# A change to a kernel

A Trainium2 kernel in raw Bass. Each change is traced through the code before it is run; then its result is given, and at the end why.

## The inputs

From the reference program:

~~~python
D_MODEL = 1024
BATCH = 1
SEQ = 512
DEPTH = 1
GRID_W = 64
CTX_LEN = 256
N_HEADS = 8
N_KV_HEADS = 2
HEAD_DIM = 64
WINDOW = 128
BLOCK = 128
ROPE_BASE = 10000.0
M_HEADS = 4
M_DIM = 128
CHUNK = 128
CONV_W = 3
ATT_WIDTH = N_HEADS * HEAD_DIM
KV_WIDTH = N_KV_HEADS * HEAD_DIM
M_WIDTH = M_HEADS * M_DIM
MIX_WIDTH = ATT_WIDTH + M_WIDTH
IN_SPLITS = (ATT_WIDTH, KV_WIDTH, KV_WIDTH, M_WIDTH, M_WIDTH, M_WIDTH, M_WIDTH, 4 * M_HEADS)
IN_COLS = sum(IN_SPLITS)
N_EXPERTS = 16
EXPERT_FF = 512
CAPACITY = 2
EPS = 1e-6
NEG = -1e30
f32 = jnp.float32
DEPTH_2 = 2
A_HEADS = 8
IDX_HEADS = 4
IDX_DIM = 64
TOPK_MAX = 256
B_HEADS = 4
B_VDIM = 2 * HEAD_DIM
D_A = A_HEADS * HEAD_DIM
D_B = B_HEADS * B_VDIM
FFN_HIDDEN = -(-8 * D_MODEL // (3 * 256)) * 256
ROPE_THETA = 10000.0
DENSE_Q_BLOCK = 128
SPARSE_Q_BLOCK = 32
POS_OFFSET_MAX = 4096
D_IN = sum(IN_WIDTHS)
_drawn_inputs = setup_inputs
def setup_inputs(seed=0):
    out = dict(first_inputs(seed))
    for name, value in second_inputs(seed + 1).items():
        if name != "x":
            out[name + "_2"] = value
    return out
def setup_inputs(seed=0):
    import zlib
    import numpy as np
    out = dict(_drawn_inputs(seed))
    spreads = {}
    factors = {'norm1_w': 6.505,
     'norm2_w': 5.445,
     'q_norm_w': 8.0,
     'k_norm_w': 8.0,
     'sink': 8.0,
     'mlstm_norm_w': 5.97,
     'a_q_norm_2': 8.0,
     'a_k_norm_2': 8.0,
     'idx_k_norm_2': 5.566,
     'b_q_norm_2': 5.604,
     'b_k_norm_2': 6.222,
     'b_subln_2': 12.657,
     'ffn_norm_2': 2.829}
    for name, (base, spread) in spreads.items():
        noise = np.random.default_rng([zlib.crc32(name.encode()), seed]).standard_normal(out[name].shape)
        drawn = base * np.exp(spread * noise) if base else spread * noise
        out[name] = __import__('jax').numpy.asarray(drawn.astype(out[name].dtype))
    for name, factor in factors.items():
        out[name] = (out[name] * factor).astype(out[name].dtype)
    return out
~~~

## The kernel

This version passes the check below. Parts that the changes do not touch are left out, as marked.

~~~python
import numpy as np
import concourse.bass as bass
from concourse import mybir
from contextlib import ExitStack
F32 = mybir.dt.float32
F32R = mybir.dt.float32r
I32 = mybir.dt.int32
ALU = mybir.AluOpType
ACT = mybir.ActivationFunctionType
X = mybir.AxisListType.X
NEG = -1e30
EPS = 1e-6
# ... lines 13 to 56 left out
    def up(self, ins, *events):
        self.n += 1
        ins.then_inc(self.sem, 1)
        for e in events:
            if self.counted:
                assert self.at[e] >= self.n, e
            else:
                self.at[e] = self.n
        return (self.sem, self.n)
# ... lines 66 to 78 left out
    def wait_ge(self, sem, value):
        if self.met.get(sem.name, 0) < value:
            self.e.wait_ge(sem, value)
            self.met[sem.name] = value
class Banks:
    def __init__(self, T, first=0, n=8, shared=None):
        self.T, self.i, self.first, self.n = T, 0, first, n
# ... lines 86 to 110 left out
def body(nc, d, out, ctx):
# ... lines 112 to 115 left out
    PS = ctx.enter_context(nc.psum_tensor("PS", [128, 4096], F32))
# ... lines 117 to 139 left out
    XROWS = nc.dram_tensor("rows_dram", (512, 1024), F32, kind="Internal").ap()
# ... lines 141 to 186 left out
        after, gain, twos, needs, freed = None, None, False, None, None
# ... lines 188 to 199 left out
    def plan(w, per, ncols, split, wide=False, pad=None, own=None, pool=False, at=None, place=None):
        first = len(seq)
        for k0 in range(0, w.shape[0] // 128, per):
# ... lines 203 to 207 left out
            elif at is not None:
# ... lines 209 to 222 left out
            if split:
                m = 1024 if pad else m
                if own:
                    hi, lo = own
                else:
                    hi, lo = (x[:, 0:m] for x in take_half(q))
                q.fhi, q.flo = hi, lo
                q.hi = hi.rearrange("p (k n) -> p k n", k=q.kc)
                q.lo = lo.rearrange("p (k n) -> p k n", k=q.kc)
# ... lines 232 to 271 left out
        def __init__(self, at, after, until, slot=None):
# ... lines 273 to 288 left out
        first, place.last = place.slot is None, j
# ... lines 290 to 301 left out
            J["dn", g - 1] = [both(d["w_down"], g - 1, 128 * k, 1) for k in range(4)]
    nslot[0] = min(ring[0:NRAW] if ring[0].slot == 0 else [x for x in ring if x.slot < NRAW], key=lambda x: x.last).slot
    PARTS = ((0, 4), (4, 8), (8, 12), (12, 16), (16, 22))
    LAST_PART = len(PARTS) - 1
    PLAIN, GROUPS = 2, 11
    LOADED = {1: (2, 3), 2: (5, 4), 3: (7, 6), 4: (8, 9, 10)}
# ... lines 308 to 313 stand in the diff
    class Built:
        def __init__(self, l):
            self.used = ("built", l)
    def plan_ffn(l):
        w, wo = d["w_ffn_in_2"][l], d["w_ffn_out_2"][l]
        J["ffi", l] = [(plan(w[:, 256 * c:256 * c + 256], 4, 256, True), plan(w[:, 2816 + 256 * c:3072 + 256 * c], 4, 256, True))
                       for c in range(PLAIN)]
        plain_end = J["ffi", l][-1][1][1]
        first_over = True
        for f, (c0, c1) in enumerate(PARTS):
            for c in LOADED.get(f, ()):
# ... lines 325 to 337 left out
                form = lambda c, s: (lo, ("form", l, c, s))
                total = lambda c, s: (total_made, (l, c, s))
                raws[0].freed = lambda c=c: [form(c, UP_B), total(c, T_3)]
                raws[1].freed = lambda c=c: [form(c, T_1)]
                raws[2].freed = lambda c=c: [form(c, GATE_A), total(c, T_1), total(c, T_2)]
                raws[3].freed = lambda c=c: [form(c, GATE_B), total(c, T_4)]
            if f == 1:
                half_of[3], ring_of_halves[0] = Built(l), 4
                nhalf[0] += 1
                half_last[3] = nhalf[0]
# ... lines 348 to 354 stand in the diff
                        q.flat = q.raw.flat if q.raw else {T_1: r["up_a"].flat, T_2: T2, T_3: T3, T_4: T4}[s]
                        q.fhi, q.flo = take_half(q)
                        q.hi, q.lo = (x.rearrange("p (k n) -> p k n", k=4) for x in (q.fhi, q.flo))
            J["ffo", l, f] = [plan(wo[128 * c0:128 * c1, 512 * x:512 * x + 512], 2, 512, True) for x in range(2)]
        ring_of_halves[0] = NHL
    ROWS2 = (("idx", 1536, 324), ("bq", 1860, 512), ("bk", 2372, 512), ("bv", 2884, 512), ("aq", 0, 512),
# ... lines 361 to 386 left out
    hi, lo_v, lo_p, zero_p = signal("hi"), signal("lo_v"), signal("lo_p"), signal("zero_p")
    lo = Either(lo_v, lo_p)
    prod, turned = signal("prod"), signal("turned")
# ... lines 390 to 411 left out
    glu_v, glu_a = signal("glu_v"), signal("glu_a")
# ... lines 413 to 563 left out
    def programs(T, V, A, G, Y):
# ... lines 565 to 574 left out
        def act_hi(upto):
            while nxt["hi"] < min(upto, end["hi"]):
# ... lines 577 to 583 left out
                if q.pad:
# ... lines 585 to 588 left out
                    for k in range(8):
                        hi.up(A.e.activation(h[:, k], s[:, k], ACT.Copy, scale=q.gain(k) if q.gain else 1.0), ("k", q.i, k),
                              *([("w", q.i)] if k == 7 else []))
                else:
                    hi.up(A.e.activation(q.fhi, q.flat, ACT.Copy), ("w", q.i))
        def dve_lo(upto):
            while nxt["lo_v"] < min(upto, end["lo_v"]):
# ... lines 596 to 599 left out
                if q.pad:
                    V.wait_ge(*zero_p["lo", q.i])
                    h, l, s = widen(q, q.hi), widen(q, q.lo), widen(q, q.raw)
                    for k in range(8):
                        V.wait_ge(*hi["k", q.i, k])
                        ends = [("w", q.i)] if k == 7 else []
                        if q.gain:
                            lo_v.up(V.e.scalar_tensor_tensor(l[:, k], s[:, k], q.gain(k), h[:, k].bitcast(F32),
                                                             ALU.mult, ALU.subtract), *ends)
                        else:
                            lo_v.up(V.e.tensor_tensor(l[:, k], s[:, k], h[:, k].bitcast(F32), ALU.subtract), *ends)
                else:
                    V.wait_ge(*hi["w", q.i])
                    lo_v.up(V.e.tensor_tensor(q.flo, q.flat, q.fhi.bitcast(F32), ALU.subtract), ("w", q.i))
        def pool_lo(upto):
            while nxt["lo_p"] < min(upto, end["lo_p"]):
# ... lines 616 to 619 left out
                if q.pad:
# ... lines 621 to 623 left out
                    zero_p.up(G.e.tensor_copy(q.hi, zero), ("hi", q.i))
                    zero_p.up(G.e.tensor_copy(q.lo, zero), ("lo", q.i))
                elif q.pool:
                    G.wait_ge(*hi["w", q.i])
                    lo_p.up(G.e.tensor_tensor(q.flo, q.flat, q.fhi.bitcast(F32), ALU.subtract), ("w", q.i))
        def take(i):
            q = seq[i]
            if q.split:
                T.wait_ge(*hi["w", i])
                T.wait_ge(*lo["w", i])
# ... lines 634 to 640 left out
        def pe_rows(key, pieces, lhs, tiles, ncols, operand, emptied, after, between=lambda n: None):
            bs = {t: B.one() for t in tiles}
            per, K = seq[pieces[0]].kc, 8
            for n, i in enumerate(pieces):
                q = take(i)
                for t in tiles:
                    if n == 0:
                        B.clear(bs[t])
                    for k in range(per):
                        operand(per * n + k, t)
                        mm = mm3(ps(bs[t], ncols), lhs(per * n + k, t), (q.hi[:, k, :], q.lo[:, k, :]),
# ... lines 652 to 662 left out
        def pe_cols(key, columns, rhs, N, operand, emptied, after):
            for c, pieces in enumerate(columns):
# ... lines 665 to 667 left out
                for n, i in enumerate(pieces):
                    q = take(i)
                    for j in range(2):
# ... lines 671 to 673 left out
                        for k in range(q.kc):
                            operand(k0 + k)
                            mm = mm3(ps(bs[j], N), (q.hi[:, k, 128 * j:128 * j + 128], q.lo[:, k, 128 * j:128 * j + 128]),
# ... lines 677 to 706 left out
        def dve_norm(nm, dst, src, N, by, shift, R_, TMP, between=lambda s: None):
            for s in range(9):
# ... lines 709 to 716 left out
                if k >= 0 and shift:
                    V.wait_ge(*nhi[nm, k])
                    nlo.up(V.e.scalar_tensor_tensor(dst[1][:, k, :], TMP[:, k % 2, 0:N], shift(k),
                                                      dst[0][:, k, :].bitcast(F32), ALU.add, ALU.subtract), (nm, k))
                elif k >= 0 and k % 2 == 0:
                    V.wait_ge(*nhi[nm, k])
                    nlo.up(V.e.tensor_tensor(dst[1][:, k, :], TMP[:, k % 2, 0:N], dst[0][:, k, :].bitcast(F32),
                                               ALU.subtract), (nm, k))
        def act_norm(nm, dst, N, shift, TMP, between=lambda k: None):
            for k in range(8):
# ... lines 727 to 730 left out
                else:
                    nhi.up(A.e.activation(dst[0][:, k, :], TMP[:, k % 2, 0:N], ACT.Copy), (nm, k))
# ... lines 733 to 749 left out
        def act_rope_rows(r, src):
# ... lines 751 to 753 left out
            if r < 10:
                row_a.up(A.e.activation(rope(r)[3], src, ACT.Copy), (r, "q"))
            else:
                A.wait_ge(*rstd["rows", key[1]])
                row_a.up(A.e.activation(rope(r)[3], src, ACT.Copy, scale=RSTR[:, t:t + 1]), (r, "q"))
# ... lines 759 to 799 left out
        def dve_rope_end(r):
# ... lines 801 to 824 left out
            elif again:
# ... lines 826 to 842 left out
        def rope_copies(E, who, upto):
            while nxt_turn[who] < upto:
                r = nxt_turn[who]
                nxt_turn[who] += 1
                for j, (src, n, dst, name) in enumerate(turns_of(r)):
                    if r < 10:
                        p = ps(PB["turn", name], 128 * n).rearrange("p (g n) -> p g n", g=n)
                        high, low = (dst, dst[64:128]) if name[0] == "q" else dst
                        if who == "a":
                            E.wait_ge(*turned["turn", name])
                            split_a.up(A.e.activation(high, p, ACT.Copy), name)
                        else:
# ... lines 855 to 857 left out
                            copy_v.up(V.e.tensor_tensor(low, p, high.bitcast(F32), ALU.subtract), name)
# ... lines 859 to 865 left out
                    else:
                        copy_a.up(A.e.activation(dst, p, ACT.Copy), name)
# ... lines 868 to 912 left out
        def dve_setup():
# ... lines 914 to 931 left out
            for i in range(2):
# ... lines 933 to 937 left out
                t = set_v.up(V.e.tensor_scalar(kk, kk, MAGIC, None, ALU.subtract))
# ... lines 939 to 948 left out
        def dve_setup_late():
            for l in range(2):
                V.wait_ge(*set_a["lam", l])
                t = set_v.up(V.e.tensor_tensor(LAM[:, 4 * l:4 * l + 1], LAM[:, 4 * l + 2:4 * l + 3],
                                               LAM[:, 4 * l + 3:4 * l + 4], ALU.subtract))
# ... lines 954 to 998 left out
        def act_early():
            for name, k, n, src, dst in COLUMNS:
                if k % 2 == 1:
                    A.wait_ge(*turned[name, k])
                    copy_a.up(A.e.activation(dst[:, k, :], ps(PB[name, k], 128 * n), ACT.Copy), (name, k))
# ... lines 1004 to 1037 left out
        def mod_copy(E, pr):
            q = 0 if E is V else 1
            E.wait_ge(*prod["mod", pr])
            for g in (2 * pr, 2 * pr + 1):
# ... lines 1042 to 1046 left out
                else:
                    copy_a.up(A.e.activation(dst, src, ACT.Copy), ("mod", g, q))
# ... lines 1049 to 1104 left out
        def dve_norms1():
# ... lines 1106 to 1112 left out
            V.wait_ge(*rstd["c1"])
            V.wait_ge(*nlo["x1", 7])
            dve_norm("c1", HC, CT, 256, BY["c1"], SHIFT["c1"], RSC, TMP1, lambda s: dve_lo(q0 + 5 if s == 3 else 0))
            V.wait_ge(*nlo["c1", 7])
        def act_norms1():
# ... lines 1118 to 1123 left out
            A.wait_ge(*nlo["c1", 7])
# ... lines 1125 to 1285 left out
        def pool_proj1():
            G.wait_ge(*nlo["c1", 7])
# ... lines 1288 to 1803 left out
        def act_cells():
# ... lines 1805 to 1810 left out
            c0 = PS[:, 512 * cb:512 * cb + 432].rearrange("p (q c x) -> p q c x", q=3, c=4)
            c1 = PS[:, 512 * cb + 512:512 * cb + 728].rearrange("p (c x) -> p c x", c=6)
# ... lines 1813 to 1859 left out
        def pool_cells():
            pool_lo(J["out"][0][2] + 1)
            G.wait_ge(*turned["blk", ("a1", 3)])
            for k in KEYS:
                n = key_no[k]
                kind, dr, h, c = k
# ... lines 1866 to 1879 left out
        def dve_cells():
# ... lines 1881 to 1893 left out
            c0 = PS[:, 512 * cb:512 * cb + 432].rearrange("p (q c x) -> p q c x", q=3, c=4)
# ... lines 1895 to 2428 left out
        def dve_moe():
# ... lines 2430 to 2472 left out
            for s in range(9):
# ... lines 2474 to 2485 left out
                if s:
                    for n in range(2):
                        high, low = ye(s - 1, n)
                        V.wait_ge(*moe_a["y", s - 1, n])
                        moe_v.up(V.e.scalar_tensor_tensor(low, ps(PB["y", s - 1] + n), GC[:, s - 1:s], high.bitcast(F32),
                                                          ALU.mult, ALU.subtract), ("y", s - 1, n))
# ... lines 2492 to 2509 left out
        def index(l, who):
            for what, i, x in HEADS_BEST:
                n = 128 * (i + 1)
                score = SCO[i - 1]
                if what == "head" and who == "pe":
# ... lines 2515 to 2524 left out
                elif what == "head" and who == "act":
# ... lines 2526 to 2528 left out
                    elif i > 1:
                        A.wait_ge(*idx_v[l, i - 1, x + 2])
                    idx_a.up(A.e.activation(RL[:, x % 2, 0:n], ps(PB["ix", l, i, x], n), ACT.Relu), (l, i, x))
                elif what == "head" and who == "dve":
# ... lines 2533 to 2543 left out
                elif what == "best" and who == "dve":
# ... lines 2545 to 2560 left out
        def pe_ffn_last(n):
# ... lines 2562 to 2564 left out
            elif n == 2:
# ... lines 2566 to 2591 left out
        def pe_row_tile(q, m, t, b, key, i):
            for k in range(2):
                mm = mm3(ps(b), pair(HX1, 2 * m + k, 128 * t, 128 * t + 128), (q.hi[:, k, :], q.lo[:, k, :]),
# ... lines 2595 to 2603 left out
        def act_rows2(l):
# ... lines 2605 to 2620 left out
            for n in ("bq", "bk", "bv"):
                key = (n, l)
                r0_ = rope_no.get((key, 0))
                for m, i in enumerate(J[key]):
                    act_hi(i + 3)
                    if m == 3:
                        for t in range(4):
# ... lines 2628 to 2638 left out
                            else:
                                copy_a.up(A.e.activation(row_value(key, t), ps(PB[key, t]), ACT.Copy,
# ... lines 2641 to 2734 left out
        def pe_between(l):
# ... lines 2736 to 2753 left out
            for g, pieces in enumerate(J["gate", l]):
                bs = [D.one(), D.one()]
                for n, i in enumerate(pieces):
                    q = take(i)
                    for j in range(2):
                        if n == 0:
                            D.clear(bs[j])
                        for k in range(4):
                            mm = mm3(ps(bs[j]), (q.hi[:, k, 128 * j:128 * j + 128], q.lo[:, k, 128 * j:128 * j + 128]),
# ... lines 2763 to 2781 left out
        def pe_up(name, l, c, i, k0, halves, ring):
# ... lines 2783 to 2785 left out
            for j in range(2):
                b = ring.one()
                ring.clear(b)
                for k in range(4):
                    mm = mm3(ps(b), (q.hi[:, k, 128 * j:128 * j + 128], q.lo[:, k, 128 * j:128 * j + 128]),
# ... lines 2791 to 2798 left out
        def act_half_between(l, y):
            if y < GATES0 and y % 4 == 0:
                act_hi(J[SPARSE[y // 16], l][y % 16 // 4] + 3)
            elif GATES0 <= y < GATES0 + 64 and y % 4 == 0:
                z = y - GATES0
                act_hi(J["gate", l][z // 8][z % 8 // 4] + 3)
            elif UPB0 <= y < UPB0 + 16 and y % 4 == 0:
                act_hi(J["upb", l][(y - UPB0) // 4][0] + 3)
        def act_between(l):
            first = rope_no[("aq", l), 0]
            for y in range(UPB0 + 20):
# ... lines 2810 to 2817 left out
                if at:
# ... lines 2819 to 2822 left out
                    elif t % 2:
                        copy_a.up(A.e.activation(row_value(key, t), ps(PB[key, t]), ACT.Copy, scale=RSTR[:, t:t + 1]), (key, t))
# ... lines 2825 to 2901 left out
        def units2(l):
# ... lines 2903 to 2906 left out
            for i in range(4):
                for h in range(4):
                    u = U()
                    u.kind, u.no, u.i, u.h, u.n, u.blk = "b", len(units), i, h, 128 * (i + 1), i
# ... lines 2911 to 2927 left out
            for i in SPARSE_ROWS:
                for h in range(8):
                    u = U()
                    u.kind, u.no, u.i, u.h, u.n, u.blk = "a", len(units), i, h, 128 * (i + 1), 4 + SPARSE_ROWS.index(i)
# ... lines 2932 to 2943 left out
            for u in units:
                ring = PTB2 if u.kind == "b" or u.no % 4 < 2 else PTC2
                u.pt = ring[:, u.no % 2, 0:u.n]
                u.last_head = u.h == (3 if u.kind == "b" else 7)
# ... lines 2948 to 2968 left out
        def act_value_split(l, blk):
# ... lines 2970 to 2974 left out
            split_a.up(A.e.activation(OPH[:, 0:4, sparse_tokens(blk)], value_of(blk), ACT.Copy), ("a2", l, blk))
        def dve_value_split(l, blk):
            c = sparse_tokens(blk)
            V.wait_ge(*split_a["a2", l, blk])
            split_v.up(V.e.tensor_tensor(OPL[:, 0:4, c], value_of(blk), OPH[:, 0:4, c].bitcast(F32), ALU.subtract),
                       ("a2", l, blk))
        def pe_att2(l):
# ... lines 2982 to 2984 left out
            for s in range(len(units) + 4):
                if s < len(units):
                    u = units[s]
                    T.wait_ge(*copied[(u.kind + "q", l), u.i])
                    for t in range(u.i + 1):
                        T.wait_ge(*copied[(u.kind + "k", l), t])
                    for v in u.cs if u.kind == "b" else [] if u.h % 2 else units[s:s + 2]:
                        pe_scores(v, v.name)
                some(dense, 1)
                if 3 <= s < len(units) + 3:
                    u = units[s - 3]
                    T.wait_ge(*(diff_v["mix", l, u.no] if u.kind == "b" else evened[u.name]))
                    pe_weights_turned(u, u.full)
                some(dense, min(parts_at(s) - 1, 1))
                if s >= 4:
# ... lines 3000 to 3005 left out
                    for t in range(u.i + 1):
                        T.wait_ge(*copied[(u.kind + "v", l), t])
                    if u.kind == "b":
                        pe_values(u, u.full)
                    elif u.h % 2:
# ... lines 3011 to 3025 left out
        def soft_free(l, v):
            what, no = v.before.emptied
            return diff_v["mix", l, no] if what == "mixed" else turned["pt", ("u", l, no)]
        def dve_att2(l, index_):
# ... lines 3030 to 3032 left out
            for s in range(len(units) + 5):
# ... lines 3034 to 3038 left out
                if s < len(units):
# ... lines 3040 to 3042 left out
                    if u.kind == "a":
                        V.wait_ge(*(idx_v if u.i else idx_p)["mask", l, u.i])
                    for v in u.cs if u.kind == "b" else [] if u.h % 2 else units[s:s + 2]:
# ... lines 3046 to 3048 left out
                if 2 <= s < len(units) + 2 and units[s - 2].kind == "b":
# ... lines 3050 to 3063 left out
                if 4 <= s < len(units) + 4:
                    u = units[s - 4]
                    if u.last_head and u.kind == "b":
# ... lines 3067 to 3080 left out
                if s >= 5:
                    u = units[s - 5]
                    if u.kind == "b" and u.h == 2:
# ... lines 3084 to 3100 left out
        def act_att2(l):
# ... lines 3102 to 3104 left out
            for s in range(len(units) + 5):
# ... lines 3106 to 3114 left out
                if 18 <= s < len(units) + 2:
                    u = units[s - 2]
                    A.wait_ge(*tidy["over", l, u.no])
                    evened.up(A.e.activation(u.p, u.p, ACT.Copy, scale=u.over), u.name)
# ... lines 3119 to 3128 left out
                if s >= 5:
                    u = units[s - 5]
                    if u.kind == "b" and u.h == 2:
# ... lines 3132 to 3153 left out
        def act_mix(l):
            for c, pieces in enumerate(J["upa", l]):
                act_hi(pieces[0] + 3)
                for m in (2 * c, 2 * c + 1):
                    A.wait_ge(*mix_v["sum", l, m])
                    mix_a.up(A.e.activation(MT[0][:, m, :], gate(m // 2, 0, m % 2), ACT.Copy), ("mt", l, m))
# ... lines 3160 to 3176 left out
        def dve_merged_low(l, m):
            V.wait_ge(*mix_a["mt", l, m])
            mix_v.up(V.e.tensor_tensor(MT[1][:, m, :], gate(m // 2, 0, m % 2), MT[0][:, m, :].bitcast(F32), ALU.subtract),
# ... lines 3180 to 3182 left out
        SLU = in_(FF, 2048, 1024).rearrange("p (i n) -> p i n", i=2)
        U1, U2, U3, C22 = SQ5[:, 0, :], GTE[:, 0, :], SQ5[:, 1, :], GTE[:, 1, :]
        SLU2 = [SLU[:, i, :] for i in range(2)]
        def in_twos(x):
            return x.rearrange("p (j n) -> p j n", j=2)
        def hidden_tile(half, m):
            f = ffn_part(m)
            slot = m - PARTS[f][0]
            return AF[half][slot // 2][:, slot % 2, :]
        def hidden_pair(half, c, i):
            f = ffn_part(2 * c)
            return AF[half][c - PARTS[f][0] // 2][:, :, 256 * i:256 * i + 256]
        def ffn_part(m):
            return next(f for f, (c0, c1) in enumerate(PARTS) if c0 <= m < c1)
# ... lines 3197 to 3203 stand in the diff
            return units[n] if 0 <= n < len(units) else ("none", None, None)
        def out_piece(l, f, n):
            per = len(J["ffo", l, f][0])
            return J["ffo", l, f][n // per][n % per]
        def out_ends(l, f, n):
            per = len(J["ffo", l, f][0])
            return n % per == per - 1, n // per
        def pe_ffn(l):
            for c, both in enumerate(J["ffi", l]):
                bs = [[B.one() for _ in range(2)] for _ in range(2)]
                for x, pieces in enumerate(both):
                    for n, i in enumerate(pieces):
                        q = take(i)
                        for j in range(2):
# ... lines 3218 to 3220 left out
                            for k in range(4):
                                pe_normed(("fn", l), 4 * n + k)
                                mm = mm3(ps(b), (q.hi[:, k, 128 * j:128 * j + 128], q.lo[:, k, 128 * j:128 * j + 128]),
# ... lines 3224 to 3232 left out
                for j in range(2):
                    m = 2 * c + j
                    B.give(bs[j][0], (glu_v, ("gate", l, m)))
                    B.give(bs[j][1], (glu_v, ("up", l, m)))
            for f, (c0, c1) in enumerate(PARTS):
                if f:
                    for c in range(c0 // 2, c1 // 2):
# ... lines 3240 to 3246 stand in the diff
                T.wait_ge(*hi[q.name])
                T.wait_ge(*lo[q.name])
                T.wait_ge(*built_hi[l, 3])
                T.wait_ge(*built_lo[l, 3])
                for j in range(2):
                    for k in range(4):
                        mm = mm3(ps(b)[:, 256 * j:256 * j + 256], (q.hi[:, k, 128 * j:128 * j + 128], q.lo[:, k, 128 * j:128 * j + 128]),
                                 (SIDE[0][:, x, k, :], SIDE[1][:, x, k, :]), k == 0, k == 3)
                prod.up(mm, q.name)
                B.give(b, {GATE_A: (glu_a, ("first", l, c)), T_3: (glu_v, ("u3", l, c)), T_2: (glu_v, ("u2", l, c)),
                           T_1: (glu_v, ("u4", l, c)), GATE_B: (glu_v, ("c11", l, c)), T_4: (glu_v, ("c21", l, c)),
                           UP_B: (glu_v, ("c12", l, c))}[s])
        def pe_ffn_out(l, f):
            key, (c0, c1) = ("ffo", l, f), PARTS[f]
            for x, pieces in enumerate(J["ffo", l, f]):
                bs = [B.one() for _ in range(4)]
                for n, i in enumerate(pieces):
                    q = take(i)
                    for j in range(4):
# ... lines 3266 to 3268 left out
                        for k in range(2):
                            at = c0 + 2 * n + k
                            if f:
                                for half in range(2):
                                    T.wait_ge(*glu_a["hi", l, at // 2, half])
                                    T.wait_ge(*glu_v["lo", l, at // 2, half])
                            else:
                                T.wait_ge(*glu_a["hi", l, at])
                                T.wait_ge(*glu_v["lo", l, at])
                            mm = mm3(ps(bs[j]), (q.hi[:, k, 128 * j:128 * j + 128], q.lo[:, k, 128 * j:128 * j + 128]),
# ... lines 3279 to 3287 left out
        def act_built(l, k):
            A.wait_ge(*built_s[l, k])
            A.wait_ge(*built_n[l, k])
            built_hi.up(A.e.activation(SIDE[0][:, 0, k, :], BUILD[:, 0, :], ACT.Copy))
            built_hi.up(A.e.activation(SIDE[0][:, 1:7, k, :], BUILD[:, 2:8, :], ACT.Copy), (l, k))
        def dve_built(l, k):
# ... lines 3294 to 3297 left out
            for x in range(2):
                m = 4 * x + k
                built_n.up(V.e.scalar_tensor_tensor(BUILD[:, 2 * x:2 * x + 2, :], in_twos(XT[:, m, :]), vc("fn", 8 * l + m),
                                                    in_twos(RST[:, :]), ALU.mult, ALU.mult), (l, k))
        def dve_built_low(l, k):
            V.wait_ge(*built_hi[l, k])
            built_lo.up(V.e.tensor_tensor(SIDE[1][:, 0, k, :], BUILD[:, 0, :], SIDE[0][:, 0, k, :].bitcast(F32), ALU.subtract))
            built_lo.up(V.e.tensor_tensor(SIDE[1][:, 1:7, k, :], BUILD[:, 2:8, :], SIDE[0][:, 1:7, k, :].bitcast(F32),
                                          ALU.subtract), (l, k))
        def pool_built(l, k):
# ... lines 3308 to 3312 left out
            built_s.up(G.e.tensor_tensor(s3, a11, a21, ALU.subtract))
            G.wait_ge(*t)
            t = built_s.up(G.e.tensor_tensor(s2, s1, a11, ALU.subtract))
            G.wait_ge(*t)
            built_s.up(G.e.tensor_tensor(s4, a12, s2, ALU.subtract), (l, k))
        def act_form(l, c, s):
            q = J["form", l, c, s]
# ... lines 3320 to 3327 left out
            hi.up(A.e.activation(q.fhi, q.flat, ACT.Copy), q.name)
        def low_of_form(E, signal_, l, c, s):
            q = J["form", l, c, s]
            E.wait_ge(*hi[q.name])
            signal_.up(E.e.tensor_tensor(q.flo, q.flat, q.fhi.bitcast(F32), ALU.subtract), q.name)
# ... lines 3333 to 3336 left out
        def pool_third(l, c):
            up_b, up_a = raw_of(G, l, c, "up_b"), raw_of(G, l, c, "up_a")
            if c > PLAIN:
                G.wait_ge(*lo["form", l, c - 1, T_3])
                G.wait_ge(*total_p[l, c - 1, T_2])
                if 2 * c == PARTS[ffn_part(2 * c)][0]:
                    G.wait_ge(*glu_v["lo", l, c - 1, 0])
            else:
                G.wait_ge(*prod["w", J["ffi", l][-1][1][1]])
                G.wait_ge(*glu_v["lo", l, 2 * PLAIN - 1])
            total_p.up(G.e.tensor_tensor(T3, up_b, up_a, ALU.subtract), (l, c, T_3))
        def dve_first(l, c):
            up_a, gate_a = raw_of(V, l, c, "up_a"), raw_of(V, l, c, "gate_a")
            V.wait_ge(*total_p[l, c, T_3])
            total_v.up(V.e.tensor_tensor(up_a, up_a, gate_a, ALU.subtract), (l, c, T_1))
        def pool_second(l, c):
            gate_a = raw_of(G, l, c, "gate_a")
            G.wait_ge(*total_p[l, c, T_3])
            if c > PLAIN:
                G.wait_ge(*lo["form", l, c - 1, T_2])
                G.wait_ge(*total_p[l, c - 1, T_4])
            total_p.up(G.e.tensor_tensor(T2, T3, gate_a, ALU.add), (l, c, T_2))
        def pool_fourth(l, c):
            gate_b = raw_of(G, l, c, "gate_b")
            G.wait_ge(*total_p[l, c, T_2])
            if c > PLAIN:
                G.wait_ge(*lo["form", l, c - 1, T_4])
# ... lines 3364 to 3370 stand in the diff
            V.wait_ge(*glu_a["first", l, c])
            V.wait_ge(*glu_v["act", l, c - 1, 0] if c > PLAIN else glu_a["silu", l, 2 * PLAIN - 2])
            t = glu_v.up(V.e.tensor_tensor(U2, U1, ps(PB["form", l, c, T_2]), ALU.add), ("u2", l, c))
            V.wait_ge(*t)
            V.wait_ge(*glu_v["c21", l, c - 1] if c > PLAIN else glu_v["act", l, 2 * PLAIN - 1])
            glu_v.up(V.e.tensor_tensor(U3, U2, ps(PB["form", l, c, T_3]), ALU.add), ("u3", l, c))
        def dve_c22(l, c):
            V.wait_ge(*prod["form", l, c, T_1])
            V.wait_ge(*glu_v["u3", l, c])
            V.wait_ge(*glu_v["act", l, c - 1, 1] if c > PLAIN else glu_a["silu", l, 2 * PLAIN - 1])
            d_ = ps(PB["form", l, c, T_1])
            glu_v.up(V.e.tensor_tensor(C22, U3, d_, ALU.add), ("c22", l, c))
# ... lines 3383 to 3388 stand in the diff
            A.wait_ge(*glu_v["c11", l, c])
            glu_a.up(A.e.activation(SLU2[0], SLU2[0], ACT.Silu), ("silu", l, c, 0))
        def dve_c21(l, c):
            V.wait_ge(*prod["form", l, c, T_4])
            V.wait_ge(*glu_v["lo", l, c - 1, 1] if c > PLAIN else glu_v["lo", l, 2 * PLAIN - 1])
            glu_v.up(V.e.tensor_tensor(SLU2[1], U3, ps(PB["form", l, c, T_4]), ALU.add), ("c21", l, c))
        def act_silu_b(l, c):
            A.wait_ge(*glu_v["c21", l, c])
            glu_a.up(A.e.activation(SLU2[1], SLU2[1], ACT.Silu), ("silu", l, c, 1))
        def dve_act_b(l, c):
            V.wait_ge(*glu_a["silu", l, c, 1])
            V.wait_ge(*glu_v["c22", l, c])
            glu_v.up(V.e.tensor_tensor(SLU2[1], SLU2[1], C22, ALU.mult), ("act", l, c, 1))
        def dve_act_a(l, c):
            V.wait_ge(*prod["form", l, c, UP_B])
            V.wait_ge(*glu_v["u4", l, c])
            t = glu_v.up(V.e.tensor_tensor(U2, U2, ps(PB["form", l, c, UP_B]), ALU.add), ("c12", l, c))
# ... lines 3406 to 3422 stand in the diff
                    for n, i in enumerate(pieces):
                        act_hi(i + 3)
                        u = 4 * c + 2 * x + n
                        if u in (2, 4, 6):
                            act_built(l, u // 2 - 1)
                for j in range(2):
                    m = 2 * c + j
                    A.wait_ge(*glu_v["gate", l, m])
                    if m >= 2:
                        A.wait_ge(*glu_v["lo", l, m - 2])
                    glu_a.up(A.e.activation(SLU[:, j, :], GTE[:, j, :], ACT.Silu), ("silu", l, m))
                for j in range(2):
                    m = 2 * c + j
                    A.wait_ge(*glu_v["act", l, m])
                    glu_a.up(A.e.activation(hidden_tile(0, m), SLU[:, j, :], ACT.Copy), ("hi", l, m))
            units = ffn_units(l)
# ... lines 3439 to 3447 stand in the diff
                    kind, x, y = units[due]
                    if kind == "form":
                        act_form(l, x, y)
                    else:
                        act_hi(out_piece(l, x, y) + 1)
                    due += 1
                if n >= len(units) - 2:
                    act_hi(out_piece(l, LAST_PART, PARTS[-1][1] - PARTS[-1][0] - 1) + 2 + n - (len(units) - 2))
# ... lines 3456 to 3464 stand in the diff
                act_sums(l, 1)
        def act_sums(l, x):
            key = ("ffo", l, LAST_PART)
            for m in range(4 * x, 4 * x + 4):
                A.wait_ge(*added[key, m])
                act_gained(("an", 1), m)
                act_square_added(key, m, SQ5)
        def dve_ffn(l):
            dve_rstd(("out2", l), 512, RST)
            V.wait_ge(*rstd["out2", l])
            for c, both in enumerate(J["ffi", l]):
                for x, pieces in enumerate(both):
                    for n, i in enumerate(pieces):
# ... lines 3478 to 3483 left out
                        if (x, n) == (1, 0):
                            for j in range(2):
                                m = 2 * c + j
                                V.wait_ge(*prod["fi", l, m, 0])
                                if m >= 2:
                                    V.wait_ge(*glu_a["silu", l, m - 2])
                                glu_v.up(V.e.tensor_tensor(GTE[:, j, :], ps(PB["fi", l, m, 0]), RST[:, :], ALU.mult),
                                         ("gate", l, m))
                for j in range(2):
                    m = 2 * c + j
                    V.wait_ge(*prod["fi", l, m, 1])
                    if m >= 2:
                        V.wait_ge(*glu_v["act", l, m - 2])
                    t = glu_v.up(V.e.tensor_tensor(SQ5[:, j, :], ps(PB["fi", l, m, 1]), RST[:, :], ALU.mult), ("up", l, m))
                    V.wait_ge(*t)
                    V.wait_ge(*glu_a["silu", l, m])
                    glu_v.up(V.e.tensor_tensor(SLU[:, j, :], SLU[:, j, :], SQ5[:, j, :], ALU.mult), ("act", l, m))
                    V.wait_ge(*glu_a["hi", l, m])
                    glu_v.up(V.e.tensor_tensor(hidden_tile(1, m), SLU[:, j, :], hidden_tile(0, m).bitcast(F32),
                                               ALU.subtract), ("lo", l, m))
            units = ffn_units(l)
            due = 2
            for n in range(len(units)):
                what, c, s = unit_at(units, n - 1)
                if what == "form":
                    if s == T_2:
# ... lines 3510 to 3528 stand in the diff
                    dve_lo(out_piece(l, LAST_PART, PARTS[-1][1] - PARTS[-1][0] - 1) + 2 + n - (len(units) - 2))
                if n == 0:
                    dve_built_low(l, 2)
                    dve_built(l, 3)
# ... lines 3533 to 3541 stand in the diff
        def dve_ffn_added(l, f, x):
            key, stat = ("ffo", l, f), f == LAST_PART and l == 0
            for m in range(4 * x, 4 * x + 4):
                if stat and m >= 2:
                    dve_square_added(key, m - 1, SQ5)
# ... lines 3547 to 3551 left out
        def pool_ffn(l):
            for k in range(4):
                pool_built(l, k)
            units = ffn_units(l)
            for n in range(len(units)):
                for ahead in (0, 2, 3, 4):
# ... lines 3558 to 3566 stand in the diff
                    elif ahead == 2 and s in (T_1, GATE_B):
                        low_of_form(G, lo_p, l, c, s)
        OR = ORM[:, :].rearrange("p (t f) -> p t f", t=4)
        def pe_result():
            for k in range(8):
# ... lines 3572 to 3594 left out
        def scalar_engine():
# ... lines 3596 to 3609 left out
            for f in range(1, 2):
                for t in range(4):
                    A.wait_ge(*turned["or", t, f])
                    copy_a.up(A.e.activation(OR[:, t, 512 * f:512 * f + 512], ps(PB["or", t, f]), ACT.Copy), ("or", t, f))
# ... lines 3614 to 3640 left out
        def sync_engine():
            wide = False
            sync_tokens()
            for q in seq:
# ... lines 3645 to 3648 left out
                if q.before:
# ... lines 3650 to 3653 left out
                    elif p.split:
                        Y.wait_ge(*hi["w", p.i])
                        Y.wait_ge(*lo["w", p.i])
# ... lines 3657 to 3660 left out
                elif q.after == "rows":
                    Y.wait_ge(*prod["mb", 1, 3])
                elif q.after == "out":
                    Y.wait_ge(*prod["out", 7])
                elif q.after == "router":
                    Y.wait_ge(*prod["router"])
                elif q.after == "stored":
                    Y.wait_ge(s_rows, 64)
                elif q.after == "slots":
                    Y.wait_ge(*prod["slots", 3])
                elif q.after == "back":
                    Y.wait_ge(*prod[("moe", 2), 7])
                elif NRAW <= q.slot < NRAW + NRX and not wide:
# ... lines 3674 to 3703 left out
def kernel(**inputs):
# ... lines 3705 to 3708 left out
    for name in _INS:
        a = np.ascontiguousarray(inputs[name])
        arrays[f"in_{name}_dram"] = a
        d[name] = nc.dram_tensor(f"in_{name}_dram", a.shape, mybir.dt.from_np(a.dtype), kind="ExternalInput").ap()
    arrays["in_cst_dram"] = CONSTS
    d["cst"] = nc.dram_tensor("in_cst_dram", CONSTS.shape, F32, kind="ExternalInput").ap()
    out = nc.dram_tensor("out_0_dram", (1, 512, 1024), F32, kind="ExternalOutput").ap()
# ... lines 3716 to 3718 left out
~~~

## The check

Each version is built for the chip and then run in the instruction-level simulator with its race detector on. The run must end, and the outputs must be finite and agree with the reference within bounds. A version can fail by a data race, a semaphore race, a deadlock, NaN or inf, wrong values, a read of memory that it has not written, or a refusal by the build. The simulator fills memory that was never written with NaN and refuses most reads of bytes that still belong to an earlier tile. The race detector takes semaphore waits and drains, with what follows from them, as order. Queue order serves between TensorE's matmuls and transposes, except in the row-tile case below; on another engine it does not order a compute instruction's write after an earlier compute instruction's read, whatever the distance. It also counts as data races, when nothing orders them, two engines on one PSUM bank and 32-partition quadrant, reads included; two matmuls from different row tiles of one tiling mode into one bank and quadrant; and two Pool instructions in which different Q7 cores both read or both write the same 16 partitions, the cores being counted from each operand's start partition. A wait on an engine's compute instruction covers its earlier compute instructions. Most reads of SBUF or PSUM bytes last written under another tensor's name are refused, padding included.

## Change 1, to the kernel above

~~~diff
--- before.py
+++ after.py
@@ -308,6 +308,7 @@
     OVER_HALVES = (3, 5, 7, 8, 10)
     xraw_slot = [None] * 4
     GATE_A, T_3, T_2, T_1, GATE_B, T_4, UP_B = range(7)
+    IN_TURN = (GATE_A, GATE_B, UP_B, T_3, T_2, T_1, T_4)
     OPERAND_OF = {GATE_A: 0, GATE_B: 1, T_4: 2, T_1: 3, T_2: 4, T_3: 5, UP_B: 6}
     class Form:
         pass
@@ -348,7 +349,7 @@
             if f:
                 for c in range(c0 // 2, c1 // 2):
                     r = J["raws", l, c]
-                    for s in range(7):
+                    for s in IN_TURN:
                         q = J["form", l, c, s] = Form()
                         q.name = q.used = ("form", l, c, s)
                         q.raw = {GATE_A: r["gate_a"], GATE_B: r["gate_b"], UP_B: r["up_b"]}.get(s)
@@ -3197,7 +3198,7 @@
         def ffn_units(l):
             units = [("out", 0, n) for n in range(4)]
             for f, (c0, c1) in list(enumerate(PARTS))[1:]:
-                units += [("form", c, s) for c in range(c0 // 2, c1 // 2) for s in range(7)]
+                units += [("form", c, s) for c in range(c0 // 2, c1 // 2) for s in IN_TURN]
                 units += [("out", f, n) for n in range(c1 - c0)]
             return units
         def unit_at(units, n):
@@ -3240,7 +3241,7 @@
                         pe_forms(l, c)
                 pe_ffn_out(l, f)
         def pe_forms(l, c):
-            for s in range(7):
+            for s in IN_TURN:
                 q, x, b = J["form", l, c, s], OPERAND_OF[s], B.one()
                 PB["form", l, c, s] = b
                 B.clear(b)
@@ -3364,7 +3365,7 @@
             total_p.up(G.e.tensor_tensor(T4, gate_b, T2, ALU.subtract), (l, c, T_4))
         def act_first(l, c):
             A.wait_ge(*prod["form", l, c, GATE_A])
-            A.wait_ge(*glu_v["c11", l, c - 1] if c > PLAIN else glu_v["act", l, 2 * PLAIN - 1])
+            A.wait_ge(*glu_v["u2", l, c - 1] if c > PLAIN else glu_v["act", l, 2 * PLAIN - 1])
             glu_a.up(A.e.activation(U1, ps(PB["form", l, c, GATE_A]), ACT.Copy), ("first", l, c))
         def dve_u(l, c):
             V.wait_ge(*prod["form", l, c, T_2])
@@ -3383,6 +3384,7 @@
             glu_v.up(V.e.tensor_tensor(U2, U2, d_, ALU.add), ("u4", l, c))
         def dve_c11(l, c):
             V.wait_ge(*prod["form", l, c, GATE_B])
+            V.wait_ge(*glu_a["first", l, c])
             V.wait_ge(*glu_v["lo", l, c - 1, 0] if c > PLAIN else glu_v["lo", l, 2 * PLAIN - 2])
             glu_v.up(V.e.tensor_tensor(SLU2[0], U1, ps(PB["form", l, c, GATE_B]), ALU.add), ("c11", l, c))
         def act_silu_a(l, c):
@@ -3406,17 +3408,15 @@
             V.wait_ge(*t)
             V.wait_ge(*glu_a["silu", l, c, 0])
             glu_v.up(V.e.tensor_tensor(SLU2[0], SLU2[0], U2, ALU.mult), ("act", l, c, 0))
-        def act_hidden(l, c):
+        def act_hidden(l, c, half):
             f = ffn_part(2 * c)
             A.wait_ge(*prod[("ffo", l, f - 1), 7])
-            for half in (1, 0):
-                A.wait_ge(*glu_v["act", l, c, half])
-                glu_a.up(A.e.activation(hidden_pair(0, c, half), in_twos(SLU2[half]), ACT.Copy), ("hi", l, c, half))
-        def dve_hidden(l, c):
-            for half in (1, 0):
-                V.wait_ge(*glu_a["hi", l, c, half])
-                glu_v.up(V.e.tensor_tensor(hidden_pair(1, c, half), in_twos(SLU2[half]),
-                                           hidden_pair(0, c, half).bitcast(F32), ALU.subtract), ("lo", l, c, half))
+            A.wait_ge(*glu_v["act", l, c, half])
+            glu_a.up(A.e.activation(hidden_pair(0, c, half), in_twos(SLU2[half]), ACT.Copy), ("hi", l, c, half))
+        def dve_hidden(l, c, half):
+            V.wait_ge(*glu_a["hi", l, c, half])
+            glu_v.up(V.e.tensor_tensor(hidden_pair(1, c, half), in_twos(SLU2[half]),
+                                       hidden_pair(0, c, half).bitcast(F32), ALU.subtract), ("lo", l, c, half))
         def act_ffn(l):
             for c, both in enumerate(J["ffi", l]):
                 for x, pieces in enumerate(both):
@@ -3439,9 +3439,9 @@
             due = 2
             for n in range(len(units)):
                 what, c, s = unit_at(units, n - 1)
-                if (what, s) == ("form", T_3):
+                if (what, s) == ("form", GATE_B):
                     act_first(l, c)
-                if (what, s) == ("form", GATE_B):
+                if (what, s) == ("form", UP_B):
                     act_silu_a(l, c)
                 upto = n + 2 if n == 0 else n + 3
                 while due <= min(upto, len(units) - 1):
@@ -3456,9 +3456,9 @@
                 if n == 1:
                     act_built(l, 3)
                 if (what, s) == ("form", T_4):
+                    act_hidden(l, c, 0)
                     act_silu_b(l, c)
-                if (what, s) == ("form", UP_B):
-                    act_hidden(l, c)
+                    act_hidden(l, c, 1)
                 if l == 0 and what == "out" and c == LAST_PART and out_ends(l, c, s)[0]:
                     act_sums(l, out_ends(l, c, s)[1])
             if l == 0:
@@ -3510,19 +3510,18 @@
                         dve_u(l, c)
                     elif s == T_1:
                         dve_c22(l, c)
+                        dve_act_a(l, c)
                     elif s == GATE_B:
                         dve_c11(l, c)
                     elif s == T_4:
                         dve_c21(l, c)
-                    elif s == UP_B:
-                        dve_act_a(l, c)
                 while due <= min(n + 2, len(units) - 1):
                     kind, x, y = units[due]
                     if kind == "out":
                         dve_lo(out_piece(l, x, y) + 1)
                     elif y not in (T_1, GATE_B):
                         low_of_form(V, lo_v, l, x, y)
-                    if (kind, y) == ("form", GATE_A):
+                    if (kind, y) == ("form", UP_B):
                         dve_first(l, x)
                     due += 1
                 if n >= len(units) - 2:
@@ -3533,9 +3532,9 @@
                 elif n == 2:
                     dve_built_low(l, 3)
                 if what == "form" and s == T_4:
+                    dve_hidden(l, c, 0)
                     dve_act_b(l, c)
-                if what == "form" and s == UP_B:
-                    dve_hidden(l, c)
+                    dve_hidden(l, c, 1)
                 kind, f, y = units[n]
                 if kind == "out" and out_ends(l, f, y)[0]:
                     dve_ffn_added(l, f, out_ends(l, f, y)[1])
@@ -3558,9 +3557,9 @@
                     what, c, s = unit_at(units, n + ahead)
                     if what != "form":
                         continue
-                    if (ahead, s) == (4, GATE_A):
+                    if (ahead, s) == (3, GATE_A):
                         pool_third(l, c)
-                    elif (ahead, s) == (3, GATE_A):
+                    elif (ahead, s) == (2, GATE_A):
                         pool_second(l, c)
                     elif (ahead, s) == (0, GATE_A):
                         pool_fourth(l, c)
~~~

### Trace

1. Hunks in order.
- `IN_TURN` is added: GATE_A, GATE_B, UP_B, T_3, T_2, T_1, T_4. The plan of half slots, `ffn_units` and `pe_forms` all use it.
- `act_first` waits for `u2` of c-1 instead of `c11` before it writes U1. `dve_c11` gains a wait on `first`.
- `act_hidden` and `dve_hidden` take one half per call, and their order becomes 0 then 1.
- `act_first` is issued after unit GATE_B and `act_silu_a` after UP_B. `act_hidden` surrounds `act_silu_b` after T_4.
- `dve_act_a` moves to T_1, `dve_first` to the slot of UP_B, and `dve_hidden` surrounds `dve_act_b` after T_4.
- Pool's third and second sums come one unit later.

2. Numbering. Let GATE_A of column pair c be unit g. Then GATE_B is g+1, UP_B g+2, T_3 g+3, T_2 g+4, T_1 g+5, T_4 g+6. For c=2, g=4. ScalarE issues the form of unit n+3 at n (`upto`). VectorE issues lows at n+2, and Pool issues the lows of T_1 and GATE_B at n+2. Combining code runs at n = unit+1. All four programs and the plan share `IN_TURN`, so half slots are taken and consumed in one order.

3. Are the sums ready for their forms?
- Third sum: Pool at g-3; ScalarE form T_3 at g.
- Second sum: Pool at g-2; form T_2 at g+1.
- `dve_first`: VectorE at g, after the low of UP_B; form T_1 at g+2.
- Fourth sum: Pool at g; form T_4 at g+3.

For c=2 this gives Pool n=1, 2 and 4, all inside `range(len(units))`. `dve_first` overwrites up_a in place. Its reader, the third sum, is covered by `total_p[l, c, T_3]`. No sum is issued behind its own consumer.

4. Are T3, T2 and T4 overwritten too soon? Third(c+1) is at Pool g+4 and waits for `lo` of T_3 (VectorE g+1) and for `total_p` T_2. Second(c+1), at g+5, waits for `lo` of T_2 (VectorE g+2) and for T_4's total, which is the other reader of T2. Fourth(c+1), at g+7, waits for `lo` of T_4 (VectorE g+4). Each `lo` follows its `hi`, so both readers are covered. The waits hold in the new order, and each is issued before it is needed.

5. U1 is SQ5[:,0], with readers `c11` and `u2`. VectorE now issues `c11` at g+2 and `u2` at g+5, so `u2` is the last reader. A wait on it covers the earlier `c11`. The read in `c11` formerly lay behind `dve_u`'s wait on `first`; it now comes before, and the added wait supplies that order. For c=2 the wait is `act, 2*PLAIN-1`, after all plain use of SQ5.

6. U2, U3 and C22. `dve_u` reads banks T_2 and T_3. It waits for prod T_2, and T_3 is earlier on TensorE. `c21` reads U3 without a wait on `u3`, but `dve_c22` at g+6 waited for `u3`, before `c21` at g+7. `dve_act_a` at g+6 waits for prod UP_B and `u4`, then for `c12` through `t`, and for silu 0. U2 is rewritten in c+1 only after `act` c,0, U3 after `c21`, and C22 after `act` c,1. The arithmetic is unchanged: gate first is U1+GATE_B, and up first is (U2+T_1)+UP_B.

7. SLU2[0] is now filled early, at g+2, while half 0 of c-1 must be finished. `dve_hidden(c-1, 0)` is issued at VectorE g, and `c11` waits for that `lo`, which itself waited for `hi`. SLU2[1] is filled at g+7 after `lo` c-1,1, issued at g. At c=2 the waits name the plain lows of m=2 and m=3. Silu a (ScalarE g+3) follows `c11`. Nothing is unordered here.

8. Does the order 0 then 1 weaken a wait meant for the last half? `pool_third` at the first c of a part waits for `glu_v["lo", l, c - 1, 0]`, formerly the last low and now the first. The instruction writes T3 and reads raws. For c=3 there is no such wait, though `hidden` of c=2 may run beside it, so T3 cannot share SLU. Nor can T3 lie in the hidden tiles: third(4) waits for no `ffo` product, while TensorE still reads the tiles of part 1 then. The wait therefore guards no bytes of half 1. `pe_ffn_out` waits for both halves by name. The suspicion closes.

9. PSUM banks. Each form takes one bank. If B turns over eight banks (its setup is partly left out), the seven of one c are distinct. UP_B's bank is now held until `c12` at VectorE g+6. In the middle of a part its next taker is T_3 of c+1, unit g+10. At a part's end the first group of four out banks at g+7 includes it. `c12` depends only on prod UP_B, `u4` and ready `u3`, all before unit g+7, so no cycle forms. T_4's bank is freed by `c21`, which waits for an earlier low.

10. Deadlock on the engines. At n=g ScalarE does forms, then hidden(c-1,0), silu b, hidden(c-1,1). VectorE does `c21`, the low of UP_B, `dve_first`, hidden(c-1,0), `act_b`, hidden(c-1,1). ScalarE's hidden 0 needs `act` c-1,0 from VectorE n=g-1. Silu b needs `c21`, first in n=g. `act_b` needs silu b, which sits behind ScalarE's forms and hidden 0. VectorE's low of UP_B needs ScalarE's form from g-1. At n=g+2 `c11` needs `first`, issued at the head of ScalarE's n=g+2, which waits for prod GATE_A and `u2` c-1. The alternation closes at both ends: the last column c=10 is followed by out units, where n still runs for T_4+1.

11. Half slots and raws. Form n+3 is issued at n, as before, and with a ring of four it needs the product of unit n-1. Raw slots are freed by named events: up_b by UP_B and T_3, up_a by T_1, gate_a by GATE_A, T_1 and T_2, gate_b by GATE_B and T_4. All readers still appear. T_1's low is later, at Pool g+3, but before third(c+1) at g+4. The exact load slots are in left-out lines and are not judged.

12. Tail. SQ5 is reused by `act_sums` only after `added`, VectorE instructions behind the last `c21`. No shape or dtype changed.

13. Weighing: every moved read has an event. The riskiest access is the early read of U1 in `dve_c11`, closed by `V.wait_ge(*glu_a["first", l, c])`, with its reverse closed by the wait on `u2`. The forecast is that the version passes; the remaining doubt lies in the unseen bank and load bookkeeping.

Verdict before the run: it passes the check (chance of passing: 87 in 100).

### Result

The version passed the check. It also gave the right result on a Trainium2 chip.

## Why change 1 passed

A near version failed with a data race:

~~~text
RaceCondition: Single-core race (core 0)
READ(FF_67) without proper synchronization with prior op WRITE(FF_67) which is Activation instruction #820, but this READ is only synchronized with Activation instructions through #818.
Prior Instruction I-19590 : ACT Activation out=[dt.float32@FF_67_set:[[3072, 128], [1, 512]]] in=[dt.float32@PS_set+1536:[[4096, 128], [1, 512]], 0, 1, 0] func=ActivationFunctionType.Copy  update:S[glu_a]++1
Current Instruction I-15811 : DVE TensorTensor wait:S[prod]>=425 out=[dt.float32@FF_67_set+2048:[[3072, 128], [1, 512]]] in=[dt.float32@FF_67_set:[[3072, 128], [1, 512]], dt.float32@PS_set+2048:[[4096, 128], [1, 512]]] op=AluOpType.add  update:S[glu_v]++1
~~~

From that version to this one:

~~~diff
--- before.py
+++ after.py
@@ -3385,4 +3385,5 @@
         def dve_c11(l, c):
             V.wait_ge(*prod["form", l, c, GATE_B])
+            V.wait_ge(*glu_a["first", l, c])
             V.wait_ge(*glu_v["lo", l, c - 1, 0] if c > PLAIN else glu_v["lo", l, 2 * PLAIN - 2])
             glu_v.up(V.e.tensor_tensor(SLU2[0], U1, ps(PB["form", l, c, GATE_B]), ALU.add), ("c11", l, c))
~~~

The easiest place to break is U1, `SQ5[:, 0, :]`. `act_first` writes it on ScalarE and `dve_c11` reads it on VectorE. In the old order `dve_c11` came after `dve_u`, whose `V.wait_ge(*glu_a["first", l, c])` also covered the later read. With `IN_TURN`, GATE_B comes second, so `dve_c11` runs before `dve_u` and needs its own wait. The version has it.

The near version lacks only that line. Its message names Activation #820, a Copy from `PS_set+1536` into `FF_67_set`, and the VectorE add that reads `FF_67_set` and `PS_set+2048` and writes `FF_67_set+2048`. These are `act_first` and `dve_c11`: U1 plus the GATE_B bank into SLU2[0]. The remaining waits ordered VectorE only through #818. The product of GATE_B says that the matmuls are done, not that ScalarE has copied GATE_A's bank.

The reverse direction holds through `glu_v["u2", l, c - 1]`: `u2` is now U1's last reader, behind `c11` on VectorE.

The deciding rule, that engines are ordered only by semaphores, comes from the Trainium skill's architecture overview, and the message confirms the missing order. The near version on a chip: not run.

The trace in hindsight. Step 5 decided it: it found that the `c11` read "now comes before" `dve_u`'s wait and that "the added wait supplies that order". The near version's race is exactly that pair. Recounted: g=4 for c=2, Pool sums at n=1, 2 and 4, and UP_B's bank next taken at g+10. Step 8 rests on an inference, since T3's placement is left out. Steps 9 and 11 rest on left-out bank and load code, and step 12 on the left-out body of `act_square_added`. The pass settles those doubts for the checker; on the chip one correct result was seen.

To carry over. When pipeline stages are reordered, list for each moved read the waits that earlier stages on its engine used to supply, and check that the read is still behind a wait that covers the writer or now has its own; also re-find the last reader for the next overwrite.
